# A change to a kernel

A Trainium2 kernel in raw Bass. Each change is traced through the code before it is run; then its result is given, and at the end why.

## The inputs

From the reference program:

~~~python
D_MODEL = 1024
BATCH = 1
SEQ = 512
DEPTH = 2
GRID_W = 64
CTX_LEN = 256
CHUNK = GRID_W
N_EVEN = (DEPTH + 1) // 2
N_ODD = DEPTH // 2
EPS = 1e-6
GDN_HEADS = 4
GDN_DK = 128
GDN_DV = 128
GDN_QK = GDN_HEADS * GDN_DK
GDN_V = GDN_HEADS * GDN_DV
SHORT_CONV = 3
GLA_HEADS = 4
GLA_DK = 64
GLA_DV = 128
GLA_QK = GLA_HEADS * GLA_DK
GLA_V = GLA_HEADS * GLA_DV
GLA_GATE_RANK = 16
GLA_GATE_TAU = 16.0
AB_SIZES = (GDN_QK, GDN_QK, GDN_V, GDN_V, 2 * GDN_HEADS, 2 * GDN_HEADS, GLA_QK, GLA_QK, GLA_V, GLA_V, 2 * GLA_GATE_RANK)
AB_SPLITS = tuple(sum(AB_SIZES[: i + 1]) for i in range(len(AB_SIZES) - 1))
AB_WIDTH = sum(AB_SIZES)
MIX_WIDTH = GDN_V + GLA_V
HY_ORDER = 2
HY_SHORT = 3
HY_EMB = 33
HY_BANDS = (HY_EMB - 1) // 2
HY_HIDDEN = 64
HY_MIN_DECAY = math.log(1e-2) / 1.5
HY_MAX_DECAY = math.log(1e-2) / 0.3
HY_SHIFT = 0.05
D_FF = -(-8 * D_MODEL // (3 * 256)) * 256
D_FF_2 = 2816
FFN_RES_SCALE = 0.5
RMS_EPS = 1e-6
PLE_DIM = 256
QBLK = 128
A_HEADS = 8
B_HEADS = 8
def setup_inputs(seed=0):
    out = dict(first_inputs(seed))
    for name, value in second_inputs(seed + 1).items():
        if name != "x":
            out[name + "_2"] = value
    return out
def setup_inputs(seed=0):
    import zlib
    import numpy as np
    out = dict(_drawn_inputs(seed))
    spreads = {}
    factors = {'c_ctx': 3.422,
     'norm1_w': 6.455,
     'norm2_w': 6.483,
     'gdn_norm_w': 8.0,
     'gla_gate_b': 8.0,
     'gla_norm_w': 8.0,
     'hy_pos_b1': 3.112,
     'hy_freq': 8.0,
     'ple_norm_2': 200.0,
     'ev_sinks_2': 18.161,
     'ev_cq_norm_2': 8.0,
     'ev_ckv_norm_2': 6.489,
     'ffb_norm_2': 8.0,
     'od_b_f_2': 22.44,
     'od_w_in_2': 5.12,
     'od_w_out_2': 5.211}
    for name, (base, spread) in spreads.items():
        noise = np.random.default_rng([zlib.crc32(name.encode()), seed]).standard_normal(out[name].shape)
        drawn = base * np.exp(spread * noise) if base else spread * noise
        out[name] = jnp.asarray(drawn.astype(out[name].dtype))
    for name, factor in factors.items():
        out[name] = (out[name] * factor).astype(out[name].dtype)
    return out
~~~

## The kernel

This version passes the check below. Parts that the changes do not touch are left out, as marked.

~~~python
import math
import numpy as np
import concourse.bass as bass
from concourse import mybir
from concourse.alu_op_type import AluOpType as ALU
F32 = mybir.dt.float32
F32R = mybir.dt.float32r
I32 = mybir.dt.int32
ACT = mybir.ActivationFunctionType
AX = mybir.AxisListType
D = 1024
L = 512
# ... lines 13 to 17 left out
K = 1024
BASE = 16512
R0 = 82 * K
# ... lines 21 to 43 left out
    def put(self, name, *keys, n=1):
        s = self.sem(name)
        self.count[name] += n
        self.newest = (name, self.count[name])
        for key in keys:
            assert key not in self.value, key
            self.value[key] = self.newest
        return s, n
# ... lines 52 to 54 left out
    def at(self, key):
        if key in self.value:
            name, v = self.value[key]
        elif self.known:
            name, v = self.known[key]
        else:
            name, v = "unknown", 1
        return self.sem(name), v
    def now(self):
        name, v = self.newest
        return self.sems[name], v
# ... lines 66 to 73 left out
        before = self.held.get(i)
# ... lines 75 to 78 left out
    def of(self, group):
        return self.psum[self.bank[group] if group in self.bank else self.known.get(group, 0)]
# ... lines 81 to 84 left out
        self.j, self.n, self.src, self.r0, self.nk, self.c0, self.ncols = j, n, src, r0, nk, c0, ncols
# ... lines 86 to 88 left out
    def add(self, key, name, lead, r0, nk, c0, ncols, split=True):
# ... lines 90 to 183 left out
        self.nc, self.I, self.out = nc, I, out
        self.ev = Events(nc, known_events)
        self.psum = [nc.alloc_psum_tensor(f"ps{i}", [128, 512], F32) for i in range(8)]
        self.bk = Banks(self.psum, known_banks)
        self.W = weights_in_order()
        self.named = {}
        sb = self.sb
# ... lines 191 to 216 left out
    def sb(self, name, shape, off, dt=F32):
        n = self.named[name] = self.named.get(name, -1) + 1
        return self.nc.alloc_sbuf_tensor_at(f"{name}_{n}" if n else name, shape, dt, offset=BASE + off)
# ... lines 220 to 222 left out
    def col(self, name, i=0, n=1, rows=128):
        o = PK[name][0]
        return self.pk[0:rows, o + i:o + i + n]
# ... lines 226 to 250 left out
def room(k, pe, group, among=ALL7):
    ps, before = k.bk.take(group, among)
    if before is not None:
        pe.wait_ge(*k.ev.at(("out",) + before))
    return ps
def load_chunk(k, sp, j):
# ... lines 257 to 259 left out
    src = k.I[c.src[0]]
    for x in c.src[1]:
        src = src[x]
    kp = min(128, src.shape[0] - c.r0)
    src = src[c.r0:c.r0 + c.nk * kp, c.c0:c.c0 + c.ncols].rearrange("(k p) c -> p k c", p=kp)
# ... lines 265 to 305 left out
    for kk in range(kt):
# ... lines 307 to 314 left out
def lin_pe(k, pe, st, keys, kt, X, xkeys, widths=((0, 512),), among=ALL7, after=None, together=0, lead=(), first=0):
# ... lines 316 to 321 left out
    for m, key, s, M, ends in blocks[together:]:
# ... lines 323 to 327 left out
        for t0, n in widths:
# ... lines 329 to 337 left out
            used = [("used", c.n)] if ends and t0 == widths[-1][0] else []
# ... lines 339 to 361 left out
def square_act(k, act, tag, i, src, n=L, made=None):
# ... lines 363 to 366 left out
def sum_pe(k, pe, tag, i, last, ps, lhs, n=L):
# ... lines 368 to 370 left out
def std_act(k, act, tag, last, ps, dst, n=L):
# ... lines 372 to 376 left out
def apply_act(k, act, tag, nk, n, B, X, x0=0, between=None):
    for i in range(nk):
# ... lines 379 to 381 left out
        hi, src = X[0][:, i, x0:x0 + n], k.sq[i % 3][:, 0:n]
# ... lines 383 to 386 left out
def apply_dve(k, dve, tag, src, nk, n, rs, A, B, X, x0=0, between=None):
# ... lines 388 to 425 left out
        ps = k.bk.of(("busy", tag))
    else:
        ps = room(k, pe, ("busy", tag))
# ... lines 429 to 431 left out
        ins = pe.matmul(ps[:, :], w[:, 0:128], w[:, 0:512], start=True, stop=True)
# ... lines 433 to 435 left out
    ps, n = k.psum[NB], pool_squares(tag)
    parts = [(k.sq[2], ("sqsum", tag, n - 1))] + [(k.sq[m % 2], ("sq", tag, m)) for m in range(n, 8)]
    for i, (src, there) in enumerate(parts):
# ... lines 439 to 448 left out
    ps = room(k, pe, ("rs", tag))
    pe.wait_ge(*k.ev.at(("rcol", tag)))
    for t in range(4):
        ins = pe.matmul(ps[:, t * 128:t * 128 + 128], k.rcol[:, t:t + 1].to_broadcast([128, 128]), k.ident[:, :], start=True,
                        stop=True)
# ... lines 454 to 457 left out
    ps = k.psum[NB]
    pe.wait_ge(*k.ev.at(("sqsum", tag, 7)))
    for t in range(4):
        ins = pe.matmul(ps[:, t:t + 1], k.sq[2][:, t * 128:t * 128 + 128], k.onesD[:, 0:1], start=t == 0, stop=t == 3)
# ... lines 462 to 483 left out
    apply_act(k, act, tag, 8, L, B, k.X, between=between)
# ... lines 485 to 523 left out
    ev, tmp, acc = k.ev, k.sq[0][:, :], k.sq[1][:, :]
# ... lines 525 to 554 left out
        if step is not None and m in stops:
            step()
    lin_pe(k, pe, st, keys_of(st, D), 8, X, xkeys, after=after, first=first)
# ... lines 558 to 599 left out
    ev = k.ev
# ... lines 601 to 611 left out
    ev = k.ev
# ... lines 613 to 615 left out
        ps = room(k, pe, ("mod0", cc))
        pe.wait_ge(*ev.at(("raw", c.j)))
        for kk in range(8):
# ... lines 619 to 624 left out
    ps = room(k, pe, ("mod0 cols",))
# ... lines 626 to 630 left out
        ins = tr(k, pe, o[:, m, :], k.mrow[0:2, m * 128:m * 128 + 128])
    ins.then_inc(*ev.put("pe_mod", ("mm", "mod0 cols")))
def ctx_norm_pe(k, pe):
    ps = k.psum[NB]
# ... lines 635 to 637 left out
        ins = pe.matmul(ps[:, t:t + 1], k.sqc[:, 0, t * 128:t * 128 + 128], k.onesD[:, 0:1], start=True, stop=True)
    ins.then_inc(*k.ev.put("pe_sum", ("summed", "nc", 7)))
def ctx_spread_pe(k, pe):
    ps = room(k, pe, ("rs", "nc"), (5,))
    pe.wait_ge(*k.ev.at(("rcol", "nc")))
    for t in range(2):
        ins = pe.matmul(ps[:, t * 128:t * 128 + 128], k.rcol[:, t:t + 1].to_broadcast([128, 128]), k.ident[:, :], start=True,
                        stop=True)
    ins.then_inc(*k.ev.put("pe_sum", ("rstd", "nc")))
def start_act(k, act):
    ev = k.ev
# ... lines 649 to 717 left out
    ev = k.ev
# ... lines 719 to 780 left out
def load_mod(k, sp, x, stage_first):
# ... lines 782 to 784 left out
    src = k.I["mod_w"][i][:, cc * 256:cc * 256 + 256].rearrange("(k p) c -> p k c", p=128)
    sp.dma_start(k.mslot[x % 3][:, :, :], src).then_inc(*k.ev.put(f"d_mod{x % 3}", ("mod raw", x), n=16))
def mod_fin_pe(k, pe, x):
    ps = room(k, pe, ("modf", x), AB5 if x < MODS_PROJ else ALL7)
    pe.wait_ge(*k.ev.at(("macc", x)))
    for s in range(2):
        ins = pe.matmul(ps[:, s:s + 1], macc_of(k, x)[:, s * 128:s * 128 + 128], k.ones[:, 0:1], start=True, stop=True)
# ... lines 792 to 812 left out
    for kk in range(1, 8):
        dve.wait_ge(*k.ev.now())
        ins = dve.scalar_tensor_tensor(acc, raw[:, kk, :], k.cs[:, kk, 0:1], acc, ALU.mult, ALU.add)
# ... lines 816 to 824 left out
class Steps:
# ... lines 826 to 833 left out
    def rest(self):
# ... lines 835 to 874 left out
        ps = room(k, pe, ("qkn", m, t0), AB5)
# ... lines 876 to 910 left out
        for kk in range(8):
# ... lines 912 to 938 left out
    ev = k.ev
# ... lines 940 to 1013 left out
    ev, buf = k.ev, k.pad[m % 2]
# ... lines 1015 to 1029 left out
    ev = k.ev
# ... lines 1031 to 1147 left out
    for hp in range(2):
# ... lines 1149 to 1152 left out
    for hp in range(2):
# ... lines 1154 to 1185 left out
    ev = k.ev
    ps = room(k, pe, ("gab cols",), RING6)
# ... lines 1188 to 1190 left out
        ins = tr(k, pe, ps[:, t * 16:t * 16 + 16], k.gab[:, tok(t)])
# ... lines 1192 to 1196 left out
        ps = room(k, pe, ("lkt", t), RING6)
# ... lines 1198 to 1204 left out
    ps = room(k, pe, ("cc",), RING6)[:, 0:96].rearrange("p (f d t h) -> p f d t h", f=2, d=2, t=6)
# ... lines 1206 to 1210 left out
    for d, hp, j, s, part in scan_order():
# ... lines 1212 to 1217 left out
    ev, put, t = k.ev, k.ev.put, TTS[d][j]
# ... lines 1219 to 1228 left out
        ps = bank("eR")
# ... lines 1230 to 1232 left out
        ps = bank("kk")
        both(ps, lambda hh: k.kT[:, h0 + hh, tok(t)], lambda hh: k.kT[:, h0 + hh, tok(t)]).then_inc(*put(sig, ("mm", "kk") + me))
    elif s == "at":
        ps = bank("at")
        both(ps, lambda hh: k.kT[:, h0 + hh, tok(t)], lambda hh: k.qT[:, h0 + hh, tok(t)]).then_inc(*put(sig, ("mm", "at") + me))
    elif s == "NT":
        ps = bank("NT")
# ... lines 1240 to 1244 left out
        ps = bank("BT")
        pe.wait_ge(*ev.at(("BT",) + me))
        pe.wait_ge(*ev.at(("X",) + me))
        ins = both(ps, lambda hh: k.BT[:, d, h0 + hh], lambda hh: X[:, hh])
# ... lines 1249 to 1254 left out
        ps = bank("X")
# ... lines 1256 to 1260 left out
        ps = bank("kt")
# ... lines 1262 to 1265 left out
        ps = bank("u0")
# ... lines 1267 to 1271 left out
        ps = bank("u")
# ... lines 1273 to 1281 left out
        ps = bank("S")
# ... lines 1283 to 1285 left out
        ps = bank("o")
# ... lines 1287 to 1297 left out
    ev, put = k.ev, k.ev.put
    tts = (TTS[0][j], TTS[1][j])
    if s == "lla":
        ps = room(k, pe, ("la", j), RING6)
# ... lines 1302 to 1306 left out
        ps = room(k, pe, ("bc", j), RING6)
# ... lines 1308 to 1313 left out
        ps = room(k, pe, ("kd", j), RING6)
# ... lines 1315 to 1331 left out
        ps = room(k, pe, ("kv", j, c, d), KV)
# ... lines 1333 to 1342 left out
        ps = room(k, pe, ("lo", j, d), RING6)
# ... lines 1344 to 1357 left out
    ev = k.ev
# ... lines 1359 to 1364 left out
    act.activation(k.spl, k.spl, ACT.Exp, scale=-1.0).then_inc(*ev.put("act_prep"))
# ... lines 1366 to 1371 left out
    ps = k.bk.of(("cc",))[:, 0:96].rearrange("p (f d t h) -> p f d t h", f=2, d=2, t=6)
# ... lines 1373 to 1377 left out
    for d, hp, j, s, part in scan_order():
# ... lines 1379 to 1384 left out
    ev, put, t = k.ev, k.ev.put, TTS[d][j]
# ... lines 1386 to 1424 left out
    ev, put = k.ev, k.ev.put
# ... lines 1426 to 1453 left out
    ev = k.ev
# ... lines 1455 to 1479 left out
        ins = dve.tensor_tensor(k.cc[:, 4, d], k.cc[:, 2, d], k.bx[:, :, 4 * d:4 * d + 4], ALU.mult)
# ... lines 1481 to 1485 left out
    for d, hp, j, s, part in scan_order():
# ... lines 1487 to 1491 left out
def gdn_step_dve(k, dve, d, hp, j, s, part, made):
    ev, put, t = k.ev, k.ev.put, TTS[d][j]
# ... lines 1494 to 1505 left out
            ins = dve.scalar_tensor_tensor(k.N_[:, d, h0 + hh], ps("kk")[:, hh * 128:hh * 128 + 128], bd[:, hh:hh + 1],
                                           k.N_[:, d, h0 + hh], ALU.mult, ALU.mult)
# ... lines 1508 to 1511 left out
        dve.tensor_tensor(k.atg[:, d, hs], b2(ps("at")[:, :]), k.atg[:, d, hs], ALU.mult).then_inc(
            *put(sig, ("at",) + me, ("out", "at") + me))
    elif s == "Xn":
        dve.wait_ge(*mm("X"))
        o = XX[:, 0 if part < 4 else 1]
        dve.tensor_tensor(o, o, b2(ps("X")), ALU.subtract).then_inc(
# ... lines 1518 to 1524 left out
    elif s == "u":
# ... lines 1526 to 1528 left out
        dve.wait_ge(*ev.at(("kc", d, hp, j)))
        if (j, part) == (0, 0):
            dve.wait_ge(*ev.at("ub zero"))
        dve.tensor_tensor(k.ub[d][hp][part][rs], k.UK[d][hp][rs, 0], b2(ps("u")[rs, :]), ALU.subtract).then_inc(
# ... lines 1533 to 1538 left out
                                           ps("S")[:, hh * 128:hh * 128 + 128], ALU.mult, ALU.add)
# ... lines 1540 to 1547 left out
def gla_step_dve(k, dve, j, s, part, made):
    ev, put = k.ev, k.ev.put
    tts = (TTS[0][j], TTS[1][j])
    if s == "lla":
# ... lines 1552 to 1558 left out
        dve.scalar_tensor_tensor(k.la[:, :], k.la[:, :], 0.0, k.la2[:, :], ALU.min, ALU.subtract).then_inc(
# ... lines 1560 to 1608 left out
        ps = k.bk.of(("kv", j, c, d))
# ... lines 1610 to 1614 left out
    ev = k.ev
# ... lines 1616 to 1623 left out
        for hp in range(2):
# ... lines 1625 to 1627 left out
    for d, hp, j, s, part in scan_order():
# ... lines 1629 to 1632 left out
    ev, put, t = k.ev, k.ev.put, TTS[d][j]
# ... lines 1634 to 1671 left out
def z0_half_act(k, act, g):
    c = k.W[("z0", 0)]
    act.wait_ge(*k.ev.at(("raw", c.j)))
    act.wait_ge(*k.ev.at(("used", c.n - NH)))
    act.activation(z0_half(k.part(k.whi, c), g), z0_half(k.raw(c), g), ACT.Copy).then_inc(
        *k.ev.put("act_whi", ("z0 hi half", g)))
def z0_half_dve(k, dve, g):
    c = k.W[("z0", 0)]
    dve.wait_ge(*k.ev.at(("z0 hi half", g)))
    dve.tensor_tensor(z0_half(k.part(k.wlo, c), g), z0_half(k.raw(c), g), z0_half(k.part(k.whi, c), g).bitcast(F32),
                      ALU.subtract).then_inc(*k.ev.put("dve_wlo", ("z0 lo half", g), *([("raw free", c.j)] if g else [])))
def busy_pe(k, pe, name, n):
    ps = room(k, pe, ("busy", name))
    for i in range(n):
        ins = pe.matmul(ps[:, :], k.ident[:, :], k.h[:, i, :], start=True, stop=True)
    ins.then_inc(*k.ev.put("pe_busy", ("out", "busy", name)))
def z0_first_pe(k, pe):
# ... lines 1689 to 1691 left out
    for kk in range(8):
# ... lines 1693 to 1695 left out
        for m in range(2):
# ... lines 1697 to 1699 left out
            if kk == 7:
                ins.then_inc(*k.ev.put("pe_lin", ("mm", "z0", m, 0), *([("used", c.n)] if m else [])))
def ab_pe(k, pe):
    ev = k.ev
    ends_of(k, pe, "gdn", ("act", "dve", "pool"))
    ps = room(k, pe, ("sum", "hn"))
# ... lines 1706 to 1739 left out
    ev = k.ev
# ... lines 1741 to 1775 left out
def ab_dve(k, dve):
    ev = k.ev
# ... lines 1778 to 1789 left out
    def low(y):
        dve.wait_ge(*ev.at(("yhi", y)))
        dve.tensor_tensor(k.Y[1][:, y, :], k.gtmp[y % 4][:, :], k.Y[0][:, y, :].bitcast(F32), ALU.subtract).then_inc(
# ... lines 1793 to 1814 left out
def ffn_pe(k, pe, i, norm, tag, step=None):
    st, ev = FFNS[i][0], k.ev
    for part, c0, nch in FFN_PARTS:
        for c in range(c0, c0 + nch):
            for what in ("g", "u"):
                w = k.W[(st, what, c)]
                hi, lo = k.hi(w), k.lo(w)
                if (part, c, what) == (0, 0, "g"):
# ... lines 1823 to 1825 left out
                    for kk in range(8):
                        pe.wait_ge(*ev.at(("x", norm, kk)))
                        for s in range(2):
# ... lines 1829 to 1831 left out
                            if kk == 7:
                                ins.then_inc(*ev.put("pe_ffn", ("mm", st, what, c, s), *([("used", w.n)] if s else [])))
                for s in range(2) if (part, c, what) != (0, 0, "g") else ():
# ... lines 1835 to 1841 left out
                    ins.then_inc(*ev.put("pe_ffn", ("mm", st, what, c, s), *([("used", w.n)] if s else [])))
# ... lines 1843 to 1851 left out
        for cc in range(4):
            bs = [room(k, pe, (st, "d", part, cc * 2 + s)) for s in range(2)]
            for q in range(2):
# ... lines 1855 to 1857 left out
                for s in range(2):
                    o = slice(s * 128, s * 128 + 128)
                    for kk in range(nch):
                        m = q * nch + kk
                        if cc == 0 and s == 0:
                            pe.wait_ge(*ev.at(("hd", st, part, m)))
# ... lines 1864 to 1872 left out
def ffn_act(k, act, i, norm, tag):
    st, ev = FFNS[i][0], k.ev
    for part, c0, nch in FFN_PARTS:
        for c in range(c0, c0 + nch):
            if (norm, c) == ("n5", 2):
                std_act(k, act, "n4", 7, k.psum[NB], k.sq[0][:, :])
            for s in range(2):
# ... lines 1880 to 1890 left out
                if m >= 4:
                    act.wait_ge(*ev.at(("hd", st, part, m - 4)))
# ... lines 1893 to 1922 left out
def ffn_dve(k, dve, i, norm, tag, gate, step=None):
    st, ev = FFNS[i][0], k.ev
    for part, c0, nch in FFN_PARTS:
        for c in range(c0, c0 + nch):
# ... lines 1927 to 1932 left out
            for s in range(2) if norm in LATE else ():
                m = (c - c0) * 2 + s
                dve.wait_ge(*ev.at(("mm", st, "g", c, s)))
                if m >= 4:
                    dve.wait_ge(*ev.at(("hd", st, part, m - 4)))
# ... lines 1938 to 1941 left out
            for s in range(2):
# ... lines 1943 to 1951 left out
                dve.tensor_tensor(k.HD[1][:, m, :], buf[:, :], k.HD[0][:, m, :].bitcast(F32), ALU.subtract).then_inc(
                    *ev.put("dve_ffn", ("hd", st, part, m)))
# ... lines 1954 to 1981 left out
            else:
                next_lo(k, dve, (st, "d", part, cc, 1))
            if step is not None:
                step()
# ... lines 1986 to 2008 stand in the diff
SLOTS = (((0, 0), (1, 1)), ((2, 0), (2, 1)), ((1, 0), (0, 1)), ((3, 0), (3, 1)))
def hy_fill(s):
    return HY_BLOCKS[3 + 3 * s:6 + 3 * s]
def hy_key(block):
# ... lines 2013 to 2017 left out
def hy_sp(k, sp):
    ev = k.ev
    sp.wait_ge(*ev.at(("h", "n2", 7)))
    sp.dma_start(k.CF[:, :, :, :, :], k.I["dft"]).then_inc(*ev.put("d_dft", ("in", "dft"), n=16))
    sp.dma_start(k.CI[:, :, :, :], k.I["idft"]).then_inc(*ev.put("d_idft", ("in", "idft"), n=16))
def place_sp(k, sp):
    ev = k.ev
    sp.wait_ge(*ev.at(("h", "n1", 7)))
    sp.dma_start(k.zps[0:33, :], k.I["zpos"]).then_inc(*ev.put("d_zpos", ("in", "zpos"), n=16))
    sp.dma_start(k.hw1[:, :, :], k.I["hyw"]).then_inc(*ev.put("d_hyw", ("in", "hyw"), n=16))
def hy_fetch_sp(k, sp, s):
    ev, q, n = k.ev, s // 2, s % 2
    sp.wait_ge(*ev.at(("x", "n2", 7) if s == 0 else ("pq", s - 1)))
    if n == 0:
        sp.dma_start(k.win[:, :, :], k.I["window"][:, q * 256:q * 256 + 256].rearrange("(a p) c -> p a c", p=128)).then_inc(
# ... lines 2033 to 2040 stand in the diff
    filters_pe(k, pe, 0)
    hy_block_pe(k, pe, HY_BLOCKS[2])
    pe.wait_ge(*ev.at(("in", "dft")))
    kspec_pe(k, pe, 0)
# ... lines 2045 to 2062 left out
def hy_block_pe(k, pe, block):
    st, m = hy_key(block), block[2]
    ps, c = room(k, pe, (st, m, 0)), k.W[st]
    if m == 0:
        pe.wait_ge(*k.ev.at(("lo", c.n)))
    o = slice(m * 128, m * 128 + 128)
    for kk in range(8):
        ins = mm3(pe, ps[:, :], k.hi(c)[:, kk, o], k.lo(c)[:, kk, o], k.X[0][:, kk, :], k.X[1][:, kk, :], kk == 0, kk == 7)
    ins.then_inc(*k.ev.put("pe_lin", ("mm", st, m, 0), *([("used", c.n)] if m else [])))
def kspec_pe(k, pe, s):
    pe.wait_ge(*k.ev.at(("pq", s)))
    for ri in range(2):
        for a in range(2):
# ... lines 2076 to 2080 left out
            ins.then_inc(*k.ev.put("pe_hy", ("mm", "kspec", s, ri, a)))
def fwd_pe(k, pe, s):
    ev = k.ev
    for a in range(4):
# ... lines 2085 to 2090 left out
        ins.then_inc(*ev.put("pe_hy", ("mm", "zt", s, a)))
    pe.wait_ge(*ev.at(("zt", s, 3)))
    for i, (ri, rs) in enumerate(CLASSES):
# ... lines 2094 to 2098 left out
        ins.then_inc(*ev.put("pe_hy", ("mm", "zspec", s, i)))
def inv_pe(k, pe, s):
# ... lines 2101 to 2103 left out
    for m in range(2):
        ps = room(k, pe, ("inv", s, m))
        if m == 0:
            pe.wait_ge(*ev.at(("Yf", s)))
        for r in range(4):
            for ri in range(2):
                slot, x = SLOTS[r][ri]
                ins = pe.matmul(ps[:, r * 128:r * 128 + 128], k.Yf[:, slot, x, m * 128:m * 128 + 128], k.CI[:, ri, r, :],
                                start=ri == 0, stop=ri == 1)
        ins.then_inc(*ev.put("pe_hy", ("mm", "inv", s, m)))
def blocks_pe(k, pe, st, ms, kks, X, xkeys, among=ALL7):
# ... lines 2115 to 2119 left out
    for kk in kks:
        for x in xkeys(kk):
            pe.wait_ge(*k.ev.at(x))
        for m in ms:
            c, o = k.W[(st, m // 2 * 256)], slice(m % 2 * 128, m % 2 * 128 + 128)
            ins = mm3(pe, k.bk.of((st, m, 0))[:, :], k.hi(c)[:, kk, o], k.lo(c)[:, kk, o], X[0][:, kk, :], X[1][:, kk, :],
                      kk == 0, kk == 7)
            if kk == 7:
                ins.then_inc(*k.ev.put("pe_lin", ("mm", st, m, 0), *([("used", c.n)] if m % 2 else [])))
# ... lines 2129 to 2135 left out
def place_pe(k, pe, s):
    ev = k.ev
    if s == 0:
        for x in ("zpos", "hyw"):
            pe.wait_ge(*ev.at(("in", x)))
    else:
# ... lines 2142 to 2166 stand in the diff
        if block[2] == 0 and block[1] == 0:
            next_hi(k, act, hy_key(block))
    for i in range(4):
        through_act(k, act, "kspec", 0, i, ("kspec", 0, i // 2, i % 2))
    for s in range(8):
# ... lines 2172 to 2178 stand in the diff
            through_act(k, act, "prod", s, i, ("zspec", s, i))
        if s == 7:
            break
        b1, b2, b3 = hy_fill(s)
        hy_block_act(k, act, b1)
# ... lines 2184 to 2195 left out
def hy_block_act(k, act, block):
# ... lines 2197 to 2203 left out
    act.activation(conv_dst(k, block), k.bk.of(group)[:, :], ACT.Copy, scale=conv_col(k, block, 1)).then_inc(
        *ev.put("act_hy", ("hpad",) + block, ("out",) + group))
# ... lines 2206 to 2211 left out
def tiles_high_act(k, act, i0, i1):
    if i0 == 0:
        act.wait_ge(*k.ev.at(("mm", ("hy", 3, 2), 1, 0)))
    for i in range(i0, i1):
        act.wait_ge(*k.ev.at(("gated", (i // 2) * 2 + 1, i % 2)))
        act.activation(k.X[0][:, i, :], k.zf[:, i, :], ACT.Copy).then_inc(*k.ev.put("act_hy", ("hyx hi", i)))
def through_act(k, act, what, s, i, group):
    ev, n = k.ev, cr_turn(what, s, i)
    act.wait_ge(*ev.at(("mm",) + group))
    if n >= 2:
        act.wait_ge(*ev.at(("cr used", n - 2)))
    act.activation(k.cr[n % 2][:, :], k.bk.of(group)[:, :], ACT.Copy).then_inc(*ev.put("act_hy", ("cr", n), ("out",) + group))
def hy_dve(k, dve):
    ev = k.ev
# ... lines 2226 to 2238 stand in the diff
            gate_dve(k, dve, s)
            break
        b1, b2, b3 = hy_fill(s)
        filters_dve(k, dve, s + 1)
        conv_dve(k, dve, b1)
        if s % 2:
            conv_dve(k, dve, b2)
            gate_dve(k, dve, s)
        else:
            gate_dve(k, dve, s)
            conv_dve(k, dve, b2)
        conv_dve(k, dve, b3)
# ... lines 2251 to 2267 stand in the diff
        z = zin(k, s, m)
        z2 = z.rearrange("p (r e) -> p r e", e=4)
        dve.wait_ge(*ev.at(("mm", "inv", s, m)))
        dve.scalar_tensor_tensor(z2, z2, k.col("hyskip", n * 8 + q * 2 + m),
                                 k.bk.of(("inv", s, m))[:, :].rearrange("p (e r) -> p r e", e=4), ALU.mult,
                                 ALU.add).then_inc(*ev.put("dve_hy", ("out", "inv", s, m)))
        dve.wait_ge(*ev.now())
        dve.tensor_tensor(z, z, k.uv[:, q % 2, n, m, :], ALU.mult).then_inc(*ev.put("dve_hy", ("gated", s, m)))
def tiles_low_dve(k, dve, i0, i1):
    for i in range(i0, i1):
        dve.wait_ge(*k.ev.at(("hyx hi", i)))
        dve.tensor_tensor(k.X[1][:, i, :], k.zf[:, i, :], k.X[0][:, i, :].bitcast(F32), ALU.subtract).then_inc(
            *k.ev.put("dve_hy", ("hyx", i)))
def place_dve(k, dve, i):
    ev = k.ev
    two_pi = 2.0 * math.pi
    c1 = np.float32(6.28125)
# ... lines 2285 to 2293 stand in the diff
    dve.wait_ge(*ev.now())
    dve.tensor_scalar(kk, kk, mag, None, ALU.subtract).then_inc(*ev.put("dve_hy"))
    for cst in (c1, c2, c3):
# ... lines 2297 to 2303 stand in the diff
    dve.scalar_tensor_tensor(dst, k.hpad[:, 0:L], conv_col(k, block, 0), dst, ALU.mult, ALU.add).then_inc(*ev.put("dve_hy"))
    dve.wait_ge(*ev.now())
    after = HY_BLOCKS[HY_BLOCKS.index(block) + 1:][:1]
    dve.scalar_tensor_tensor(dst, k.hpad[:, 2:2 + L], conv_col(k, block, 2), dst, ALU.mult, ALU.add).then_inc(
        *ev.put("dve_hy", ("conv",) + block, *[("padded",) + b for b in after]))
def filters_dve(k, dve, s):
    ev = k.ev
    for a in range(4):
        dve.wait_ge(*ev.at(("mm", "filt", s, a)))
        if a == 0:
            dve.wait_ge(*ev.at(("in", "win", s // 2)))
            if s > 0:
# ... lines 2316 to 2372 stand in the diff
    for s in range(8):
        for i in range(4):
            n = cr_turn("kspec", s, i)
# ... lines 2376 to 2382 stand in the diff
class Attn:
    def __init__(self, name, items, nkeys, mask, vals, scale, dest, P, PT, mcol):
        self.name, self.items, self.nkeys, self.mask, self.vals, self.scale = name, items, nkeys, mask, vals, scale
        self.dest, self.P, self.PT, self.mcol = dest, P, PT, mcol
    def p(self, i):
# ... lines 2388 to 2393 left out
    def y(self, k, part, i):
        kidx, r0, q0 = self.dest(self.items[i])
        return k.Y2[part][r0:r0 + 64, kidx, q0:q0 + 128]
# ... lines 2397 to 2403 left out
def attend_pe(k, pe, A, scores, first=0, last=None):
    ev, nm = k.ev, A.name
    for i, _, _, i2, i3, _ in A.turns(first, last):
# ... lines 2407 to 2409 left out
        if i2 is not None:
            ps = room(k, pe, (nm, "t", i2))
            pe.wait_ge(*ev.at((nm, "p", i2)))
            for a in range(A.nkeys(A.items[i2]) // 128):
                o = slice(a * 128, a * 128 + 128)
# ... lines 2415 to 2440 left out
def attend_dve(k, dve, A, first=0, last=None):
    ev, nm = k.ev, A.name
    for i, i1, _, _, _, i4 in A.turns(first, last):
# ... lines 2444 to 2455 left out
        if i4 is not None:
            dve.wait_ge(*ev.at((nm, "yhi", i4)))
            dve.tensor_tensor(A.y(k, 1, i4), A.o(k, i4), A.y(k, 0, i4).bitcast(F32), ALU.subtract).then_inc(
# ... lines 2459 to 2600 left out
def av_pe(k, pe, t):
# ... lines 2602 to 2610 left out
    ins.then_inc(*k.ev.put("pe_lin", ("mm", "av", 0, t), *([("used", c.n)] if t == 3 else [])))
def uq_pe(k, pe, hh):
# ... lines 2613 to 2621 left out
    ins.then_inc(*ev.put("pe_mla", ("mm", "uq", hh), *([("used", c.n)] if hh % 2 else [])))
# ... lines 2623 to 2640 left out
def even_act(k, act):
# ... lines 2642 to 2662 left out
    for x, i, _, i2, i3 in w_turns():
# ... lines 2664 to 2672 left out
        if x < 4:
            act.wait_ge(*ev.at(("mm", "av", 0, x)))
            act.activation(k.av[:, x, :, :].rearrange("p v (d c) -> p v d c", d=2),
                           k.bk.of(("av", 0, x))[:, 0:128].rearrange("p (v c) -> p v c", v=2).unsqueeze(2).to_broadcast(
                               [128, 2, 2, 64]), ACT.Copy, scale=k.rcol[:, x:x + 1]).then_inc(
# ... lines 2678 to 2887 left out
def halves_dve(k, dve, name, tmp, dst):
# ... lines 2889 to 2892 left out
    dve.tensor_tensor(dst, ps[:, :], tmp.bitcast(F32), ALU.subtract).then_inc(*ev.put("dve_fox", name, ("out", name)))
# ... lines 2894 to 2898 left out
def own_hi_act(k, act):
    c = k.W[("fl", 0)]
    act.wait_ge(*k.ev.at(("raw", c.j)))
    act.wait_ge(*k.ev.at(("hd", "a1", 1, 9)))
    act.activation(k.own[0][:, :, :], k.raw3(c), ACT.Copy).then_inc(*k.ev.put("act_whi", "own hi"))
def own_lo_dve(k, dve):
    c = k.W[("fl", 0)]
    dve.wait_ge(*k.ev.at("own hi"))
    dve.tensor_tensor(k.own[1][:, :, :], k.raw3(c), k.own[0][:, :, :].bitcast(F32), ALU.subtract).then_inc(
# ... lines 2908 to 2963 left out
def scores_pe(k, pe, p, kb):
    ev, q0 = k.ev, kb * 128
# ... lines 2966 to 2976 left out
def values_pe(k, pe, i):
    p, kb = FOX2[i]
    ev, q0 = k.ev, kb * 128
# ... lines 2980 to 2986 left out
def odd_act(k, act):
# ... lines 2988 to 2993 left out
    act.activation(k.lf[:, 0, :], k.lf[:, 0, :], ACT.Exp, scale=-1.0).then_inc(*ev.put("act_odd"))
    act.wait_ge(*ev.now())
    act.activation(k.lf[:, 0, :], k.lf[:, 0, :], ACT.Ln, bias=1.0).then_inc(*ev.put("act_odd", "lf sp"))
    for st, dst, scale in (("fq", k.qs, 0.125), ("fk", k.ks, 1.0)):
        for m in range(8):
# ... lines 2999 to 3001 left out
            act.activation(dst[0][:, m, :], k.bk.of((st, m, 0))[:, :], ACT.Copy, scale=scale).then_inc(
                *ev.put("act_odd", ("hi", st, m)))
            if (st, m) == ("fq", 5):
                act.wait_ge(*ev.at(("mm", "negc")))
                act.activation(k.negc[:, :, :], k.bk.of(("negc",))[:, 0:64].rearrange("p (t h) -> p t h", t=4), ACT.Copy,
                               scale=-1.0).then_inc(*ev.put("act_odd", "negc", ("out", "negc")))
# ... lines 3008 to 3012 left out
    for i in range(4):
        for t in range(4):
# ... lines 3015 to 3017 left out
            act.activation(k.fv[t][:, 2 * i:2 * i + 2, :].rearrange("p n (b c) -> p n b c", b=3)[:, :, 0:3:2, :],
                           k.bk.of(("fv", i, t))[:, 0:256].rearrange("p (n b c) -> p n b c", n=2, b=2), ACT.Copy,
                           scale=k.rcol[:, t:t + 1]).then_inc(*ev.put("act_odd", ("out", "fv", i, t)))
    next_hi(k, act, ("fv", 768))
    for i, (p, kb) in enumerate(FOX2):
        for e in range(2):
            hh, n = 2 * p + e, L - kb * 128
            act.wait_ge(*ev.at(("mm", "p2", p, kb, e)))
            if i >= 4:
                act.wait_ge(*ev.at(("fpt used", i - 4, e)))
# ... lines 3028 to 3046 left out
def odd_dve(k, dve):
# ... lines 3048 to 3065 left out
    dve.scalar_tensor_tensor(f, r[:, 0, :], 0.0, f, ALU.min, ALU.subtract).then_inc(*ev.put("dve_odd"))
# ... lines 3067 to 3070 left out
    for st, dst, scale in (("fq", k.qs, 0.125), ("fk", k.ks, 1.0)):
        for m in range(8):
# ... lines 3073 to 3081 left out
            dve.scalar_tensor_tensor(dst[1][:, m, :], k.bk.of((st, m, 0))[:, :], scale, dst[0][:, m, :].bitcast(F32), ALU.mult,
                                     ALU.subtract).then_inc(*ev.put("dve_odd", ("out", st, m, 0)))
# ... lines 3084 to 3108 left out
    for p in range(8):
# ... lines 3110 to 3121 left out
        dve.tensor_tensor(k.qs[1][:, p, :], yt[:, :], k.qs[0][:, p, :].bitcast(F32), ALU.subtract).then_inc(
# ... lines 3123 to 3139 left out
def ple_in_dve(k, dve, li):
    ev = k.ev
    dve.wait_ge(*ev.at(("px hi", li)))
    dve.tensor_tensor(k.PX[1][:, :, :], k.pT[:, :, :], k.PX[0][:, :, :].bitcast(F32), ALU.subtract).then_inc(
# ... lines 3144 to 3152 left out
def ple_up_dve(k, dve, li):
    ev, c = k.ev, k.W[("pu%d" % li, 0)]
    dve.wait_ge(*ev.at(("pu hi", li)))
    dve.tensor_tensor(k.PU[1].rearrange("p c k n -> p k c n"), up_raw(k, c),
                      k.PU[0].bitcast(F32).rearrange("p c k n -> p k c n"), ALU.subtract).then_inc(
        *ev.put("dve_ple", ("pu", li), ("raw free", c.j)))
def ple_pe(k, pe, li, norm, tag):
    ev, g, u, X = k.ev, "pg%d" % li, "pu%d" % li, gained_x(k, norm)
    for cc in range(4):
        c = k.W[(g, cc)]
        hi, lo = k.hi(c), k.lo(c)
        for s in range(2):
# ... lines 3165 to 3172 left out
            ins.then_inc(*ev.put("pe_ple", ("mm", g, cc * 2 + s), *([("used", c.n)] if s else [])))
# ... lines 3174 to 3348 left out
def scaled_h_act(k, act, norm, gain):
    for i in (6, 7):
        act.activation(k.h[:, i, :], k.h[:, i, :], ACT.Copy, scale=k.col(gain, i)).then_inc(
# ... lines 3352 to 3423 left out
def constants():
# ... lines 3425 to 3451 left out
    eo = np.concatenate([np.arange(r, L, 4) for r in (0, 2, 1, 3)])
# ... lines 3453 to 3476 left out
    rp[64:, 2] = np.concatenate([-sin, sin, -sin, sin])
    c["rope"] = rp
    se = np.zeros((128, 32), np.float32)
# ... lines 3480 to 3483 left out
    fm = np.where(t[None, :] <= t[:, None], 0.0, BIG).astype(np.float32)
    c["fmask"] = np.ascontiguousarray(np.stack([fm, fm.T], axis=1))
    return c
def col(a):
    a = np.asarray(a)
    a = a.reshape(-1, 128)
    return a.T
def lay_out(x):
    f = {}
    pk = np.zeros((128, PKW), np.float32)
    def put(name, a, rows=128):
        o, n = PK[name]
        pk[0:rows, o:o + n] = a
    cc = np.stack([np.asarray(x["c"])[0].reshape(8, 128), np.asarray(x["c_ctx"]).reshape(8, 128)], axis=1)
    put("cc", cc.reshape(16, 128).T)
    put("modb", col(x["mod_b"]))
    put("n1", col(x["norm1_w"]))
    put("n2", col(x["norm2_w"]))
# ... lines 3502 to 3508 left out
    put("mix", col(x["mix_norm_2"]))
    put("ffb", col(x["ffb_norm_2"]))
    put("ple", col(x["ple_norm_2"]))
    put("cq", col(x["ev_cq_norm_2"]))
# ... lines 3513 to 3519 stand in the diff
    put("glab", np.asarray(x["gla_gate_b"]).reshape(1, 512))
    f["pk"] = pk
    f["xT"] = np.ascontiguousarray(np.asarray(x["x"])[0].T)
    f["ctxT"] = np.ascontiguousarray(np.asarray(x["ctx"])[0].T)
    f["pT"] = np.ascontiguousarray(np.asarray(x["p_2"])[:, 0].transpose(0, 2, 1))
    gw = np.zeros((32, 512), np.float32)
# ... lines 3526 to 3535 stand in the diff
    kr = np.asarray(x["ev_w_in_2"])[:, :, 1152:1184]
    ks = np.concatenate([kr[:, :, 16:32], kr[:, :, 0:16]], axis=2)
    f["krx"] = np.ascontiguousarray(np.concatenate([ks, ks, kr, kr], axis=2))
    for k in ("mod_w", "ab_w_in", "ab_w_out", "hy_w_in", "hy_filt_out", "hy_w_out", "ffn_w1", "ffn_w3", "ffn_w2",
              "ffa_w_gate_up_2", "ffa_w_down_2", "ffb_w_gate_up_2", "ffb_w_down_2", "ple_w_gate_2", "ple_w_proj_2",
              "ev_w_in_2", "ev_w_ukv_2", "ev_w_out_2", "od_w_in_2", "od_w_out_2"):
        f[k] = np.ascontiguousarray(np.asarray(x[k]))
    return f
def make(nc, arrays):
    I = {}
    for name, a in arrays.items():
        I[name] = nc.dram_tensor(f"in_{name}", list(a.shape), F32, kind="ExternalInput").ap()
    out = nc.dram_tensor("out_0", [D, L], F32, kind="ExternalOutput").ap()
    return I, out
def kernel(**inputs):
# ... lines 3551 to 3560 left out
    return np.ascontiguousarray(r.results[0]["out_0"].T).reshape(1, L, D)
~~~

## The check

Each version is built for the chip and then run in the instruction-level simulator with its race detector on. The run must end, and the outputs must be finite and agree with the reference within bounds. A version can fail by a data race, a semaphore race, a deadlock, NaN or inf, wrong values, a read of memory that it has not written, or a refusal by the build. The simulator fills memory that was never written with NaN and refuses most reads of bytes that still belong to an earlier tile. The race detector takes semaphore waits and drains, with what follows from them, as order. Queue order serves between TensorE's matmuls and transposes, except in the row-tile case below; on another engine it does not order a compute instruction's write after an earlier compute instruction's read, whatever the distance. It also counts as data races, when nothing orders them, two engines on one PSUM bank and 32-partition quadrant, reads included; two matmuls from different row tiles of one tiling mode into one bank and quadrant; and two Pool instructions in which different Q7 cores both read or both write the same 16 partitions, the cores being counted from each operand's start partition. A wait on an engine's compute instruction covers its earlier compute instructions. Most reads of SBUF or PSUM bytes last written under another tensor's name are refused, padding included.

## Change 1, to the kernel above

~~~diff
--- before.py
+++ after.py
@@ -1986,23 +1986,25 @@
 def hy_mem(k):
     k.CF = k.sb("CF", [128, 2, 2, 2, 256], R0 + 32 * K)
     k.CI = k.sb("CI", [128, 2, 4, 128], R0 + 40 * K)
-    k.eo = k.sb("eo", [128, 2, 2, 256], R0 + 44 * K)
+    k.zt = k.sb("zt", [128, 4, 256], R0 + 44 * K)
     k.uv = k.sb("uv", [128, 2, 2, 2, L], R0 + 48 * K)
     k.zf = k.sb("zf", [128, 8, L], R0 + 64 * K)
     k.Kf = k.sb("Kf", [128, 2, 2, 512], R0 + 80 * K)
     k.pq = k.sb("pq", [128, 4, 2, 256], R0 + 88 * K)
     k.Yf = k.sb("Yf", [128, 4, 2, 256], R0 + 96 * K)
-    k.Zf = k.sb("Zf", [128, 2, 512], R0 + 104 * K)
-    k.hw1 = k.sb("hw1", [64, 3, 64], R0 + 113 * K)
+    k.near_far = k.sb("near_far", [128, 2, 2, 2, 256], R0 + 96 * K)
+    k.T = k.sb("T", [128, 2, 2, 512], R0 + 96 * K)
+    k.Zf = k.sb("Zf", [128, 2, 2, 512], R0 + 104 * K)
+    k.Q = k.sb("Q", [128, 2, 4, 256], R0 + 104 * K)
+    k.hw1 = k.sb("hw1", [64, 4, 64], R0 + 113 * K)
     k.zps = k.sb("zps", [128, L], R0 + 114 * K)
-    k.ptmp = k.sb("ptmp", [64, L], R0 + 116 * K)
-    k.zt = k.sb("zt", [128, 4, 256], R0 + 108 * K)
+    k.ptmp = k.sb("ptmp", [128, L], R0 + 116 * K)
     k.win = k.sb("win", [128, 4, 256], R0 + 112 * K)
     k.cr = [k.sb("cr", [128, 512], R0 + (116 + 2 * i) * K) for i in range(2)]
-    k.hdT = k.sb("hdT", [64, L], 80 * K)
-    k.foq = k.sb("foq", [64, 256], R0 + 122 * K)
+    k.hdT = k.sb("hdT", [128, L], 80 * K)
+    k.hdN = k.sb("hdN", [128, L], R0 + 121 * K)
     k.hpad = k.sb("hpad", [128, L + 2], R0 + 123 * K)
-    k.FO = k.sb("FO", [64, 2, 256], R0 + 120 * K)
+    k.FO = k.sb("FO", [128, 256], R0 + 120 * K)
 HY_BLOCKS = [(q, part, m) for q in range(4) for part in range(3) for m in range(2)]
 HY_SPLIT = (1, 2, 4, 5, 7, 8, 10)
 CLASSES = ((0, (0, 2)), (0, (1, 3)), (1, (2, 0)), (1, (1, 3)))
@@ -2033,8 +2035,9 @@
             *ev.put("d_win", ("in", "win", q), n=16))
     src = k.I["hy_filt_out"][0].rearrange("p (d n c) -> p d n c", d=2, n=2)[:, :, n, q * 256:q * 256 + 256]
     if s > 0:
-        sp.wait_ge(*ev.at(("mm", "filt0", s - 1)))
-    sp.dma_start(k.FO[:, :, :], src).then_inc(*ev.put("d_fo", ("in", "fo", s), n=16))
+        sp.wait_ge(*ev.at(("mm", "filt", s - 1, 3)))
+    for d in range(2):
+        sp.dma_start(k.FO[64 * d:64 * d + 64, :], src[:, d, :]).then_inc(*ev.put("d_fo", *([("in", "fo", s)] if d else []), n=16))
 def hy_pe(k, pe):
     ev = k.ev
     lin_pe(k, pe, ("hy", 0, 0), [("hy", 0, 0)], 8, k.X, lambda kk: [("x", "n2", kk)], together=2)
@@ -2142,25 +2145,30 @@
         pe.wait_ge(*ev.at(f"hd{s}"))
     ps = room(k, pe, ("hp", s))
     rows = 64 if s else 33
-    pe.matmul(ps[0:64, :], k.hw1[0:rows, s, :], (k.hdT if s else k.zps)[0:rows, :], start=True, stop=True).then_inc(
+    lhs = k.hw1[0:rows, 2:4, :].rearrange("p a b -> p (a b)") if s == 2 else k.hw1[0:rows, s, :]
+    pe.matmul(ps[0:place_rows(s), :], lhs, (k.hdT if s else k.zps)[0:rows, :], start=True, stop=True).then_inc(
         *ev.put("pe_hy", ("mm", "hp", s)))
+def place_rows(s):
+    return 128 if s == 2 else 64
 def place_act(k, act, s):
     act.wait_ge(*k.ev.at(("hp", s)))
-    act.activation(k.hdT[:, :], k.hdT[:, :], ACT.Sin).then_inc(*k.ev.put("act_hy", f"hd{s + 1}"))
+    if s == 2:
+        act.activation(k.hdN[0:64, :], k.hdT[0:64, :], ACT.Sin)
+        act.activation(k.hdN[64:128, :], k.hdT[64:128, :], ACT.Sin, scale=-1.0)
+    x = k.hdT[0:place_rows(s), :]
+    act.activation(x, x, ACT.Sin).then_inc(*k.ev.put("act_hy", f"hd{s + 1}"))
 def filters_pe(k, pe, s):
     ev = k.ev
     for a in range(4):
         ps = room(k, pe, ("filt", s, a))
         if a == 0:
-            pe.wait_ge(*ev.at(("fo", s)))
+            pe.wait_ge(*ev.at(("in", "fo", s)))
             if s == 0:
                 pe.wait_ge(*ev.at("hd3"))
-        lhs = k.hdT[:, a * 128:a * 128 + 128]
-        pe.matmul(ps[:, 0:256], lhs, k.FO[:, 1, :], start=True, stop=True)
-        pe.matmul(ps[:, 256:512], lhs, k.foq[:, :], start=True, stop=True).then_inc(*ev.put("pe_hy", ("mm", "filt", s, a)))
-    ps = room(k, pe, ("filt0", s))
-    pe.matmul(ps[0:1, 0:256], k.hdT[:, 0:1], k.FO[:, 0, :], start=True, stop=True).then_inc(
-        *ev.put("pe_hy", ("mm", "filt0", s)))
+        o = slice(a * 128, a * 128 + 128)
+        pe.matmul(ps[:, 0:256], k.hdT[:, o], k.FO[:, :], start=True, stop=True)
+        pe.matmul(ps[:, 256:512], k.hdN[:, o], k.FO[:, :], start=True, stop=True).then_inc(
+            *ev.put("pe_hy", ("mm", "filt", s, a)))
 def hy_act(k, act):
     for block in HY_BLOCKS[0:3]:
         hy_block_act(k, act, block)
@@ -2172,7 +2180,7 @@
         for a in range(4):
             act.wait_ge(*k.ev.at(("mm", "zt", s, a)))
             if a == 0 and s > 0:
-                act.wait_ge(*k.ev.at(("Yf", s - 1)))
+                act.wait_ge(*k.ev.at(("mm", "zspec", s - 1, 3)))
             act.activation(k.zt[:, a, :], k.bk.of(("zt", s, a))[:, 0:256], ACT.Copy).then_inc(
                 *k.ev.put("act_hy", ("zt", s, a), ("out", "zt", s, a)))
         for i in range(4):
@@ -2226,13 +2234,11 @@
     dve.wait_ge(*ev.at(("x", "n2", 7)))
     dve.memset(k.hpad[:, 0:1], 0.0)
     dve.memset(k.hpad[:, L + 1:L + 2], 0.0).then_inc(*ev.put("dve_hy", "hpad 0"))
-    fetched_dve(k, dve, 0)
     conv_dve(k, dve, HY_BLOCKS[0])
     conv_dve(k, dve, HY_BLOCKS[1])
     filters_dve(k, dve, 0)
     next_lo(k, dve, ("hy", 0, 0))
     conv_dve(k, dve, HY_BLOCKS[2])
-    fetched_dve(k, dve, 1)
     for s in range(8):
         prod_dve(k, dve, s)
         if s == 7:
@@ -2251,17 +2257,9 @@
         for b in (b1, b2, b3):
             if b[2] == 1:
                 next_lo(k, dve, hy_key(b))
-        if s < 6:
-            fetched_dve(k, dve, s + 2)
-        else:
+        if s == 6:
             tiles_low_dve(k, dve, 0, 6)
     tiles_low_dve(k, dve, 6, 8)
-def fetched_dve(k, dve, s):
-    ev = k.ev
-    dve.wait_ge(*ev.at(("in", "fo", s)))
-    dve.tensor_tensor(k.foq[:, :], k.FO[:, 0, :], k.FO[:, 1, :], ALU.subtract).then_inc(*ev.put("dve_hy"))
-    dve.wait_ge(*ev.now())
-    dve.tensor_tensor(k.FO[:, 1, :], k.FO[:, 1, :], k.FO[:, 0, :], ALU.add).then_inc(*ev.put("dve_hy", ("fo", s)))
 def gate_dve(k, dve, s):
     ev, q, n = k.ev, s // 2, s % 2
     for m in range(2):
@@ -2285,9 +2283,10 @@
     c2 = np.float32(two_pi - float(c1))
     c3 = np.float32(two_pi - float(c1) - float(c2))
     mag = 12582912.0
-    kk, x = k.ptmp[:, :], k.hdT[:, :]
+    rows = place_rows(i)
+    kk, x = k.ptmp[0:rows, :], k.hdT[0:rows, :]
     dve.wait_ge(*ev.at(("mm", "hp", i)))
-    dve.tensor_scalar(x, k.bk.of(("hp", i))[0:64, :], k.col("hyp", i, 1, 64), k.col("hyp", 3, 1, 64), ALU.add,
+    dve.tensor_scalar(x, k.bk.of(("hp", i))[0:rows, :], k.col("hyp", i, 1, rows), k.col("hyp", 3, 1, rows), ALU.add,
                       ALU.mult).then_inc(*ev.put("dve_hy", ("out", "hp", i)))
     dve.wait_ge(*ev.now())
     dve.tensor_scalar(kk, x, 1.0 / two_pi, mag, ALU.mult, ALU.add).then_inc(*ev.put("dve_hy"))
@@ -2297,7 +2296,12 @@
         dve.wait_ge(*ev.now())
         dve.scalar_tensor_tensor(x, kk, -float(cst), x, ALU.mult, ALU.add).then_inc(*ev.put("dve_hy"))
     dve.wait_ge(*ev.now())
-    dve.tensor_scalar(x, x, 3.1415925, -3.1415925, ALU.min, ALU.max).then_inc(*ev.put("dve_hy", ("hp", i)))
+    ins = dve.tensor_scalar(x, x, 3.1415925, -3.1415925, ALU.min, ALU.max)
+    if i == 2:
+        ins.then_inc(*ev.put("dve_hy"))
+        dve.wait_ge(*ev.now())
+        ins = dve.memset(k.hdT[64:128, 0:1], 0.0)
+    ins.then_inc(*ev.put("dve_hy", ("hp", i)))
 def conv_dve(k, dve, block):
     ev, dst = k.ev, conv_dst(k, block)
     dve.wait_ge(*ev.at(("hpad",) + block))
@@ -2316,57 +2320,45 @@
                 dve.wait_ge(*ev.at(("mm", "kspec", s - 1, 1, 1)))
         dve.tensor_tensor(k.pq[:, a, :, :], k.bk.of(("filt", s, a))[:, :].rearrange("p (x c) -> p x c", x=2),
                           k.win[:, a, :].unsqueeze(1).to_broadcast([128, 2, 256]), ALU.mult).then_inc(
-            *ev.put("dve_hy", ("out", "filt", s, a)))
-    dve.wait_ge(*ev.at(("mm", "filt0", s)))
-    dve.wait_ge(*ev.at(("out", "filt", s, 0)))
-    for x in range(2):
-        ins = dve.tensor_tensor(k.pq[0:1, 0, x, :], k.bk.of(("filt0", s))[0:1, 0:256], k.win[0:1, 0, :], ALU.mult)
-    ins.then_inc(*ev.put("dve_hy", ("pq", s), ("out", "filt0", s)))
+            *ev.put("dve_hy", ("out", "filt", s, a), *([("pq", s)] if a == 3 else [])))
+NEAR_FAR = (((0, 0), (0, 0)), ((1, 0), (1, 1)), ((0, 1), (0, 1)), ((1, 1), (1, 0)))
 def prod_dve(k, dve, s):
     ev = k.ev
-    near, far = k.eo, k.Yf[:, 2:4, :, :]
+    near, far = k.near_far[:, 0, :, :, :], k.near_far[:, 1, :, :, :]
     if s > 0:
         dve.wait_ge(*ev.at(("mm", "inv", s - 1, 1)))
-    for i, (total, rest) in enumerate((((0, 0), (0, 0)), ((1, 0), (1, 1)), ((0, 1), (0, 1)), ((1, 1), (1, 0)))):
+    for i, (total, rest) in enumerate(NEAR_FAR):
         n = cr_turn("prod", s, i)
         c = k.cr[n % 2]
         dve.wait_ge(*ev.at(("cr", n)))
         dve.tensor_tensor(near[:, total[0], total[1], :], c[:, 0:256], c[:, 256:512], ALU.add)
         dve.tensor_tensor(far[:, rest[0], rest[1], :], c[:, 0:256], c[:, 256:512], ALU.subtract).then_inc(
             *ev.put("dve_hy", ("cr used", n)))
-    t = k.eo[:, :, :, :].rearrange("p x y c -> p x (y c)")
-    zq = k.Zf[:, :, :].rearrange("p x (y c) -> p (x y) c", y=2)
+    z, t, q = k.Zf, k.T, k.Q
+    e0, e1 = k.near_far[:, :, 0, :, :], k.near_far[:, :, 1, :, :]
+    dve.wait_ge(*ev.now())
+    dve.tensor_tensor(z[:, :, :, 0:256].rearrange("p r a c -> p a r c"), e0, e1, ALU.add)
+    dve.tensor_tensor(z[:, :, :, 256:512].rearrange("p r a c -> p a r c"), e0, e1, ALU.subtract).then_inc(*ev.put("dve_hy"))
+    dve.wait_ge(*ev.now())
     dve.wait_ge(*ev.at(("cr used", cr_turn("kspec", s, 3))))
-    dve.wait_ge(*ev.at(("mm", "zspec", s, 3)))
-    for a in range(2):
-        e = far if a else near
-        dve.wait_ge(*ev.now())
-        dve.tensor_tensor(k.Zf[:, :, 0:256], e[:, 0, :, :], e[:, 1, :, :], ALU.add)
-        dve.tensor_tensor(k.Zf[:, :, 256:512], e[:, 0, :, :], e[:, 1, :, :], ALU.subtract).then_inc(*ev.put("dve_hy"))
-        kc, ks = k.Kf[:, 0, a, :], k.Kf[:, 1, a, :]
-        dve.wait_ge(*ev.now())
-        dve.tensor_tensor(t[:, 0, :], k.Zf[:, 0, :], kc, ALU.mult)
-        dve.tensor_tensor(t[:, 1, :], k.Zf[:, 1, :], ks, ALU.mult).then_inc(*ev.put("dve_hy"))
-        dve.wait_ge(*ev.now())
-        dve.tensor_tensor(t[:, 0, :], t[:, 0, :], t[:, 1, :], ALU.subtract).then_inc(*ev.put("dve_hy"))
-        dve.wait_ge(*ev.now())
-        dve.tensor_tensor(t[:, 1, :], k.Zf[:, 0, :], ks, ALU.mult)
-        dve.tensor_tensor(k.Zf[:, 1, :], k.Zf[:, 1, :], kc, ALU.mult).then_inc(*ev.put("dve_hy"))
-        dve.wait_ge(*ev.now())
-        dve.tensor_tensor(t[:, 1, :], t[:, 1, :], k.Zf[:, 1, :], ALU.add).then_inc(*ev.put("dve_hy"))
-        dve.wait_ge(*ev.now())
-        even = zq[:, 0:2, :] if a else k.zt[:, 0:2, :]
-        dve.tensor_tensor(even, t[:, :, 0:256], t[:, :, 256:512], ALU.add)
-        if a == 0:
-            dve.tensor_tensor(k.zt[:, 2:4, :], t[:, :, 0:256], t[:, :, 256:512], ALU.subtract).then_inc(*ev.put("dve_hy"))
-        else:
-            dve.tensor_tensor(zq[:, 3, :], t[:, 0, 0:256], t[:, 0, 256:512], ALU.subtract)
-            dve.tensor_tensor(zq[:, 2, :], t[:, 1, 0:256], t[:, 1, 256:512], ALU.subtract).then_inc(*ev.put("dve_hy"))
+    dve.tensor_tensor(t[:, :, :, :], z[:, :, :, :], k.Kf[:, :, :, :], ALU.mult).then_inc(*ev.put("dve_hy"))
     dve.wait_ge(*ev.now())
-    for x, o in ((0, 0), (1, 2)):
-        dve.tensor_tensor(k.Yf[:, 2 * x, :, :], k.zt[:, o:o + 2, :], zq[:, o:o + 2, :], ALU.add)
-        ins = dve.tensor_tensor(k.Yf[:, 2 * x + 1, :, :], k.zt[:, o:o + 2, :], zq[:, o:o + 2, :], ALU.subtract)
-    ins.then_inc(*ev.put("dve_hy", ("Yf", s)))
+    dve.tensor_tensor(t[:, 0, :, :], t[:, 0, :, :], t[:, 1, :, :], ALU.subtract).then_inc(*ev.put("dve_hy"))
+    dve.wait_ge(*ev.now())
+    dve.tensor_tensor(t[:, 1, :, :], z[:, 0, :, :], k.Kf[:, 1, :, :], ALU.mult)
+    dve.tensor_tensor(z[:, 1, :, :], z[:, 1, :, :], k.Kf[:, 0, :, :], ALU.mult).then_inc(*ev.put("dve_hy", ("Kf used", s)))
+    dve.wait_ge(*ev.now())
+    dve.tensor_tensor(t[:, 1, :, :], t[:, 1, :, :], z[:, 1, :, :], ALU.add).then_inc(*ev.put("dve_hy"))
+    dve.wait_ge(*ev.now())
+    ta, tb = t[:, :, :, 0:256], t[:, :, :, 256:512]
+    dve.tensor_tensor(q[:, :, 0:2, :], ta.rearrange("p r a c -> p a r c"), tb.rearrange("p r a c -> p a r c"), ALU.add)
+    dve.tensor_tensor(q[:, 0, 2:4, :], ta[:, :, 0, :], tb[:, :, 0, :], ALU.subtract)
+    dve.tensor_tensor(q[:, 1, 3, :], ta[:, 0, 1, :], tb[:, 0, 1, :], ALU.subtract)
+    dve.tensor_tensor(q[:, 1, 2, :], ta[:, 1, 1, :], tb[:, 1, 1, :], ALU.subtract).then_inc(*ev.put("dve_hy"))
+    dve.wait_ge(*ev.now())
+    q0, q1 = (q[:, a, :, :].rearrange("p (x o) c -> p x o c", o=2) for a in range(2))
+    dve.tensor_tensor(k.Yf[:, 0:4:2, :, :], q0, q1, ALU.add)
+    dve.tensor_tensor(k.Yf[:, 1:4:2, :, :], q0, q1, ALU.subtract).then_inc(*ev.put("dve_hy", ("Yf", s)))
     dve.wait_ge(*ev.now())
 def hy_pool(k, pool):
     ev = k.ev
@@ -2376,7 +2368,7 @@
             dst, c = k.Kf[:, i // 2, i % 2, :], k.cr[n % 2]
             pool.wait_ge(*ev.at(("cr", n)))
             if i == 0 and s > 0:
-                pool.wait_ge(*ev.at(("Yf", s - 1)))
+                pool.wait_ge(*ev.at(("Kf used", s - 1)))
             pool.tensor_tensor(dst[:, 0:256], c[:, 0:256], c[:, 256:512], ALU.add)
             pool.tensor_tensor(dst[:, 256:512], c[:, 0:256], c[:, 256:512], ALU.subtract).then_inc(
                 *ev.put("pool_hy", ("cr used", n)))
@@ -3513,7 +3505,8 @@
     put("ckv", col(x["ev_ckv_norm_2"]))
     put("fin2", col(x["final_norm_2"]))
     put("bf", np.asarray(x["od_b_f_2"]).T, 16)
-    put("hyp", np.stack([np.asarray(x[k])[0] for k in ("hy_pos_b1", "hy_pos_b2", "hy_pos_b3", "hy_freq")], axis=1), 64)
+    hyp = np.stack([np.asarray(x[k])[0] for k in ("hy_pos_b1", "hy_pos_b2", "hy_pos_b3", "hy_freq")], axis=1)
+    put("hyp", np.concatenate([hyp, hyp], axis=0))
     put("sinks", np.asarray(x["ev_sinks_2"]))
     put("alog", np.asarray(x["gdn_a_log"]).reshape(1, 8))
     put("dtb", np.asarray(x["gdn_dt_bias"]).reshape(1, 8))
@@ -3526,10 +3519,10 @@
     gw[0:16, 0:256] = np.asarray(x["gla_gate_w"])[0, 0]
     gw[16:32, 256:512] = np.asarray(x["gla_gate_w"])[0, 1]
     f["gw"] = gw
-    hyw = np.zeros((64, 3, 64), np.float32)
+    hyw = np.zeros((64, 4, 64), np.float32)
     hyw[0:33, 0] = np.asarray(x["hy_pos_w1"])[0]
     hyw[:, 1] = np.asarray(x["hy_pos_w2"])[0]
-    hyw[:, 2] = np.asarray(x["hy_pos_w3"])[0]
+    hyw[:, 2] = hyw[:, 3] = np.asarray(x["hy_pos_w3"])[0]
     f["hyw"] = hyw
     uq = np.asarray(x["ev_w_uq_2"]).reshape(1, 256, 8, 96)
     f["uqx"] = np.ascontiguousarray(np.concatenate([uq, uq[..., 80:96], uq[..., 64:80]], axis=3).reshape(1, 256, 1024))
~~~

### Trace

1. Hunks in order.
 - `hy_mem`: `zt` moves to R0+44K in place of `eo`. `near_far` and `T` share 96–104K with `Yf`, and `Q` shares 104–112K with an enlarged `Zf`. `hw1` gains a row, and `ptmp` and `hdT` go to 128 partitions. `hdN` is new at 121–123K, `FO` becomes [128, 256], and `foq` goes.
 - `hy_fetch_sp`: two DMAs into `FO` halves on `d_fo`; the wait becomes `("mm", "filt", s - 1, 3)`.
 - `place_pe`/`place_act`: 128 rows at s = 2, and two more Sin activations into `hdN`.
 - `filters_pe`: two matmuls per `a`; `filt0` is removed.
 - `hy_act`: the wait for `zt` becomes `("mm", "zspec", s - 1, 3)`.
 - `hy_dve`: `fetched_dve` is removed.
 - `place_dve`: row count, and a memset of `hdT[64:128, 0:1]`.
 - `filters_dve`: `("pq", s)` moves to a = 3. `prod_dve` is rewritten. `hy_pool` waits on `("Kf used", s - 1)`.
 - `lay_out`: `hyp` is doubled and `hyw` has four rows.

2. Layout. `FO` takes 1 KiB at 120–121K, `hdN` 2 KiB at 121–123K, and `hpad` starts at 123K, so these do not overlap. `near_far`, `T` and `Yf` are each 8 KiB (2·2·2·256·4), as are `Zf` and `Q`. `hw1` is 4·64·4 = 1 KiB at 113–114K, ending where `zps` begins. `hdN` is written in the place phase, earlier than `foq` was; the other tenants of 121–123K at that time are in left-out lines, so nothing is claimed there.

3. `FO` load. At s = 0 the first DMA brings `d_fo` to 16 without a key and the second brings it to 32 with `("in", "fo", 0)`. Can a wait for 32 pass early? Both DMAs add 16 in total each, so 32 needs both complete. At s = 1 the target is 64, and SP issues only after `("mm", "filt", 0, 3)`, behind the PE's wait for 32. Matmul completion is in order, so the `FO` reads are done. Closed.

4. Filter values. The upper `hdT` rows hold the same sine as the lower ones, since `hyw[:, 2] = hyw[:, 3]` and `hyp` is doubled. The first matmul gives F0 + F1; the second, with negated upper rows in `hdN`, gives F0 − F1. The old operands were `FO1 + FO0` and `FO0 − FO1`, the same. At t = 0 the memset makes the upper argument 0, so both give F0, which is what `filt0` supplied. The memset follows a wait on the clamp, and `("hp", 2)` is posted by the memset. Values close.

5. `place_act` at s = 2. ACT waits for `("hp", 2)` and then issues:
 `act.activation(k.hdN[0:64, :], k.hdT[0:64, :], ACT.Sin)`
 `act.activation(k.hdN[64:128, :], k.hdT[64:128, :], ACT.Sin, scale=-1.0)`
 `act.activation(x, x, ACT.Sin).then_inc(...)` with `x = k.hdT[0:128, :]`.
 The operands are legal: start partitions 0 and 64, SBUF to SBUF. Is the third instruction's write of `hdT` ordered after the reads by the first two? The first reads partitions 0–63, columns 0–511, at 80K; the second reads partitions 64–127 of the same bytes; the third writes all of them. Neither of the first two carries a `then_inc`, and no `act.wait_ge` stands between. The only wait precedes all three and concerns DVE's work.

6. Could anything else order that pair? The check states that queue order on an engine other than TensorE does not order a write after an earlier read, at any distance. The Trainium skill calls ScalarE's queue strict FIFO (TensorE page) and says back-to-back ACTIVATEs overlap by about 93 ns (ScalarE page), so FIFO issue is not completion. The existing code treats such pairs with a wait: the removed `fetched_dve` read `FO[:, 1, :]` into `foq`, then ran `dve.wait_ge(*ev.now())` before overwriting `FO[:, 1, :]`. The third activation's own read of `x` is one instruction and harmless; the reads by the two before it are not covered. This is an unordered read-then-write of `hdT`, on every run.

7. `hdN` to PE: `filters_pe(0)` waits for `hd3`, posted by the third activation. A wait on an ACT instruction covers the earlier ones, so both `hdN` halves are written before the matmuls read them. This order holds.

8. `prod_dve`, names. `near_far` is written in all eight [a, y, x] quarters by the four `NEAR_FAR` trips, and then `wait_ge(now)` precedes the reads into `z`. `T` is written over `near_far` only after the wait on the `z` writes. `Q` goes over `Zf` only after the wait on `t[:, 1] + z[:, 1]`, which covers all `z` reads. `Yf` goes over `T` only after the wait on `q`. Each read uses the name last written.

9. `prod_dve`, in-place pairs. `t[:, 0] - t[:, 1]` is waited for before `t[:, 1]` is rewritten. The two multiplications afterwards touch `t[:, 1]`/`z[:, 0]` and `z[:, 1]`, disjoint except for reads of `Kf`. At s = 1 and later, `near_far` waits for `("mm", "inv", s - 1, 1)`, which ends PE's reads of `Yf`. The DVE patterns have at most three free dimensions, for example `Yf[:, 0:4:2, :, :]`.

10. Remaining waits. `Kf used` is posted on the last DVE read of `Kf`, and the first multiplication was waited for, so Pool may overwrite. `zt` is no longer written by DVE, so waiting for `zspec` 3 of the previous trip ends its PE readers. `("pq", s)` on a = 3 covers earlier DVE writes. Earlier tenants of 44–48K are not printed.

11. Ranking. The arithmetic, the aliases in `prod_dve` and the semaphore targets hold. The `hdT` overwrite in `place_act(2)` has no wait after the two new readers, is certain on every schedule, and is met in the place phase before the Hyena products. The forecast is a data race on `hdT` within ACT.

Verdict before the run: it fails with a data race (chance of passing: 5 in 100).

### Result

The version failed with a data race.

~~~text
RaceCondition: Single-core race (core 0)
WRITE(hdT_173) without proper synchronization with prior op READ(hdT_173) which is Activation instruction #707, but this WRITE is only synchronized with Activation instructions through #706.
Prior Instruction I-29182 : ACT Activation wait:S[dve_hy]>=22 out=[dt.float32@hdN_174_set:[[512, 64], [1, 512]]] in=[dt.float32@hdT_173_set:[[512, 64], [1, 512]], 0, 1, 0] func=ActivationFunctionType.Sin 
Current Instruction I-29184 : ACT Activation out=[dt.float32@hdT_173_set:[[512, 128], [1, 512]]] in=[dt.float32@hdT_173_set:[[512, 128], [1, 512]], 0, 1, 0] func=ActivationFunctionType.Sin  update:S[act_hy]++1
~~~

## Why change 1 failed

Another version passed the same check. Against the failing version:

~~~diff
--- before.py
+++ after.py
@@ -2152,9 +2152,6 @@
     return 128 if s == 2 else 64
 def place_act(k, act, s):
     act.wait_ge(*k.ev.at(("hp", s)))
-    if s == 2:
-        act.activation(k.hdN[0:64, :], k.hdT[0:64, :], ACT.Sin)
-        act.activation(k.hdN[64:128, :], k.hdT[64:128, :], ACT.Sin, scale=-1.0)
     x = k.hdT[0:place_rows(s), :]
     act.activation(x, x, ACT.Sin).then_inc(*k.ev.put("act_hy", f"hd{s + 1}"))
 def filters_pe(k, pe, s):
@@ -2164,12 +2161,15 @@
         if a == 0:
             pe.wait_ge(*ev.at(("in", "fo", s)))
             if s == 0:
-                pe.wait_ge(*ev.at("hd3"))
+                pe.wait_ge(*ev.at("hdN"))
         o = slice(a * 128, a * 128 + 128)
         pe.matmul(ps[:, 0:256], k.hdT[:, o], k.FO[:, :], start=True, stop=True)
         pe.matmul(ps[:, 256:512], k.hdN[:, o], k.FO[:, :], start=True, stop=True).then_inc(
             *ev.put("pe_hy", ("mm", "filt", s, a)))
 def hy_act(k, act):
+    act.wait_ge(*k.ev.at(("x", "n2", 7)))
+    act.activation(k.hdN[0:64, :], k.hdT[0:64, :], ACT.Copy)
+    act.activation(k.hdN[64:128, :], k.hdT[64:128, :], ACT.Copy, scale=-1.0).then_inc(*k.ev.put("act_hy", "hdN"))
     for block in HY_BLOCKS[0:3]:
         hy_block_act(k, act, block)
         if block[2] == 0 and block[1] == 0:
~~~

In `place_act` at s = 2, ACT waits for `("hp", 2)` and then issues three Sin activations with no wait between them. The first two read `hdT[0:64, :]` and `hdT[64:128, :]` into `hdN`; the third, `act.activation(x, x, ACT.Sin)`, overwrites all 128 partitions of `hdT`. Neither reader increments a semaphore, so nothing orders the overwrite after them. The message names the read into `hdN` from 64 partitions (I-29182) and the 128-partition write (I-29184): the write is synchronized only through #706, and the read is #707. The deciding rule comes from the check: off TensorE, queue order does not order a write after an earlier read.

The repair deletes the two readers. `hdN` is filled in `hy_act` by Copy activations from the finished `hdT`, which nothing printed overwrites afterwards, and PE waits on `hdN`. That is a cure: the write after the read no longer exists.

Chip harm is unclear. The Trainium skill's ScalarE page says back-to-back ACTIVATEs overlap by about 93 ns, but the pages call the queue strict FIFO and the elements run in the same order, so a later write overtaking these reads is not shown.

The trace in hindsight. Steps 5 and 6 decided it: three activations, one wait before them, a full overwrite last. The result confirms the race; the other version's pass answers, for the simulator, the left-out earlier tenants of 44–48K, since the listed hunks leave the layout alone. It does not answer those of 121–123K in the place phase, because the repair writes `hdN` later, in `hy_act`, behind a wait on `("x", "n2", 7)`. No second fault was named.

To carry over. When an in-place ACT instruction gains new readers of the same buffer just before it, check for a wait between those readers and the overwrite; a shared queue does not supply that order under this checker.
